# A change to a kernel

A Trainium2 kernel in raw Bass. Each change is traced through the code before it is run; then its result is given, and at the end why.

## The inputs

From the reference program:

~~~python
D_MODEL = 1024
BATCH = 1
SEQ = 256
DEPTH = 1
EPS = 1e-6
CHUNK = 128
SSD_INNER = D_MODEL
SSD_HEADDIM = 64
SSD_HEADS = SSD_INNER // SSD_HEADDIM
SSD_GROUPS = 2
SSD_STATE = 128
SSD_CONV = 4
SSD_CONV_DIM = SSD_INNER + 2 * SSD_GROUPS * SSD_STATE
LRU_WIDTH = D_MODEL
LRU_BLOCKS = 4
LRU_BLOCK = LRU_WIDTH // LRU_BLOCKS
LRU_CONV = 4
LRU_C = 8.0
RET_HEADS = 4
RET_QK_DIM = D_MODEL // (2 * RET_HEADS)
RET_V_DIM = D_MODEL // RET_HEADS
RET_WIDTH = RET_HEADS * RET_V_DIM
ROPE_BASE = 10000.0
FFN_DIM = 3 * D_MODEL
FFN_CONV = 3
N_BRANCHES = 3
IN_SPLITS = (SSD_INNER, SSD_CONV_DIM, SSD_HEADS, LRU_WIDTH, LRU_WIDTH,
             RET_HEADS * RET_QK_DIM, RET_HEADS * RET_QK_DIM, RET_WIDTH, RET_WIDTH,
             N_BRANCHES * D_MODEL)
IN_PROJ_DIM = sum(IN_SPLITS)
DEPTH_2 = 2
CTX_LEN = 256
GRID_W = 64
CONV_W = D_MODEL // 4
CONV_K = 31
MLSTM_DH = 64
MLSTM_W = D_MODEL // 4
MLSTM_HEADS = MLSTM_W // MLSTM_DH
MLSTM_CHUNK = 64
DIFF_DH = 64
Q_BLOCK = 128
def setup_inputs(seed=0):
    out = dict(first_inputs(seed))
    for name, value in second_inputs(seed + 1).items():
        if name != "x":
            out[name + "_2"] = value
    return out
def setup_inputs(seed=0):
    import zlib
    import numpy as np
    out = dict(_drawn_inputs(seed))
    spreads = {}
    factors = {'ssd_conv_b': 3.247,
     'ssd_norm': 4.365,
     'lru_b_a': 8.0,
     'lru_b_i': 8.0,
     'norm_ffn': 3.254,
     'ffn_conv_b': 4.229,
     'norm1_g_2': 5.349,
     'norm2_g_2': 4.538,
     'conv_b_2': 7.593,
     'conv_ln_g_2': 8.0,
     'conv_ln_b_2': 8.0,
     'mlstm_norm_g_2': 8.0,
     'diff_norm_g_2': 7.104,
     'final_g_2': 2.966}
    for name, (base, spread) in spreads.items():
        noise = np.random.default_rng([zlib.crc32(name.encode()), seed]).standard_normal(out[name].shape)
        drawn = base * np.exp(spread * noise) if base else spread * noise
        out[name] = jnp.asarray(drawn.astype(out[name].dtype))
    for name, factor in factors.items():
        out[name] = (out[name] * factor).astype(out[name].dtype)
    return out
~~~

## The kernel

This version passes the check below. Parts that the changes do not touch are left out, as marked.

~~~python
import math
from contextlib import ExitStack
import numpy as np
import concourse.bass as bass
from concourse import mybir
F32 = mybir.dt.float32
F32R = mybir.dt.float32r
U32 = mybir.dt.uint32
ALU = mybir.AluOpType
ACT = mybir.ActivationFunctionType
AX = mybir.AxisListType
P = 128
D = 1024
KT = D // P
T = 256
# ... lines 16 to 18 left out
NH = 4
# ... lines 20 to 24 left out
ML_H, ML_D = 4, 64
# ... lines 26 to 28 left out
LAYERS = 2
# ... lines 30 to 112 left out
    def take(self, *shape):
        n = int(np.prod(shape))
        assert self.at + n <= self.size, (self.at, n, self.size)
        ap = self.tensor[:, self.at:self.at + n]
        self.at += n
        if len(shape) == 2:
            return ap.rearrange("p (a b) -> p a b", b=shape[1])
        if len(shape) == 3:
            return ap.rearrange("p (a b c) -> p a b c", b=shape[1], c=shape[2])
        return ap
def linker(eng, sem):
    n = [0]
    def link(ins):
        n[0] += 1
        ins.then_inc(sem, 1)
        eng.wait_ge(sem, n[0])
    return link
def build(nc, x, smalls, consts, mix_tables, tables, axial, w_in1, w_lru, w_br, w_o1, w_f1, w_f2, ada, w_in2,
          w_out2, w_q2, keys2, peer_u, peer_v, lam, out):
    ctx = ExitStack()
    with ctx:
        def sb(name, shape):
            return ctx.enter_context(nc.sbuf_tensor(name, shape, F32))
# ... lines 136 to 140 left out
        ones = sb("ones", [P, P])
        eps = sb("eps", [P, 8])
        MODS = sb("MODS", [P, LAYERS, 48, 2])
# ... lines 144 to 146 left out
        X = sb("X", [P, KT, 2, T])
        H, H_r = pair_of("H", [P, KT, 2, T])
# ... lines 149 to 151 left out
        bank = [ctx.enter_context(nc.psum_tensor(f"bank{i}", [P, 512], F32)) for i in range(8)]
        w_ready = [ctx.enter_context(nc.semaphore(f"w_ready{i}")) for i in range(NS)]
        blocks_done = ctx.enter_context(nc.semaphore("blocks_done"))
        def cc(name):
            o, n = CONST[name]
            return CS[:, o:o + n]
        def sm(name):
            o, n = SMALL[name]
            return SM[:, o:o + n]
        def mx(name):
            o, n = MIX[name]
            return MT[:, o:o + n]
        ident = cc("ident")
        order = []
        order += [(w_in1, i) for i in range(85)]
        order += [(w_br, i) for i in range(24)]
        order += [(w_o1, i) for i in range(8)]
        order += [(w_f1, i) for i in range(48)]
# ... lines 170 to 176 stand in the diff
                order += [(peer_v[l], i) for i in range(NK)]
        issued = [0]
        used = [0]
        def stream(sp, count):
            end = min(used[0] + count + NS, len(order))
            n = issued[0]
            while n < end:
                w, i = order[n]
                run = 1
                while n + run < end and order[n + run][0] is w and order[n + run][1] == i + run:
                    run += 1
                if n >= NS and run >= 4 * NS:
                    times = run // NS
                    with sp.Fori(0, times) as it:
                        for u in range(NS):
                            sp.wait_ge(blocks_done, it * NS + (n + u - NS + 1))
                            sp.dma_start(ring[:, (n + u) % NS, :], w[it * NS + (i + u)]).then_inc(w_ready[(n + u) % NS], 16)
                    n += times * NS
                else:
                    if n >= NS:
                        sp.wait_ge(blocks_done, n - NS + 1)
# ... lines 198 to 203 left out
        def col(n, kt, width=P):
            return ring[:, n % NS, kt * width:(kt + 1) * width]
        def product(pe, n, out_ap, rhs, it=None):
            arrived(pe, n, it)
            for kt in range(KT):
                mm = pe.matmul(out_ap, col(n, kt), rhs(kt), start=(kt == 0), stop=(kt == KT - 1))
            mm.then_inc(blocks_done, 1)
        def high(act, n0, m, a_hi):
            arrived(act, n0 + m)
            if m >= NH:
                act.wait_ge(blocks_done, n0 + m - NH + 1)
            act.activation(ring_hi[:, m % NH, :], ring[:, (n0 + m) % NS, :], ACT.Copy).then_inc(a_hi, 1)
        def low(eng, n0, m, a_hi, lows, pre=0):
            slot = (n0 + m) % NS
            eng.wait_ge(a_hi, m + 1 - pre)
            eng.tensor_tensor(ring_lo[:, slot, :], ring[:, slot, :], ring_hi[:, m % NH, :].bitcast(F32),
                              ALU.subtract).then_inc(lows, 1)
        def product3(pe, n0, m, lows, o, x_hi, x_lo):
# ... lines 222 to 229 left out
            mm.then_inc(blocks_done, 1)
        class Phase:
            def __init__(self, *names):
                self.names = names
            def __enter__(self):
                self.sems = [nc.alloc_semaphore(n) for n in self.names]
                self.block = nc.Block()
                return (self.block.__enter__(), *self.sems)
            def __exit__(self, *e):
                self.block.__exit__(*e)
                for s in self.sems:
                    nc.gpsimd.sem_clear(s)
                    nc.release_semaphore(s)
# ... lines 243 to 246 left out
        def rms_phase(jobs, parts=None):
            n0 = used[0]
            with Phase("squares", "sums", "roots", "v_chain", "normed", "highs", "first_hi", "first_lo") as (
                    block, squares, sums, roots, v_chain, normed, highs, first_hi, first_lo):
                mark = A.at
                sq = A.take(2, KT, T)
                rs = A.take(2, T)
                @block.sync
                def _(sp):
                    stream(sp, 0)
                @block.scalar
                def _(act):
                    for j, (src, dst, gain, shift) in enumerate(jobs):
                        if j >= 2:
                            act.wait_ge(sums, j - 1)
                        for kt in range(KT):
                            act.activation(sq[:, j % 2, kt, :], src(kt), ACT.Square, scale=D ** -0.5).then_inc(squares, 1)
# ... lines 264 to 266 left out
                    for j in range(len(jobs)):
                        act.wait_ge(sums, j + 1)
                        act.activation(rs[:, j % 2, :], bank[j % 4][:, 0:T], ACT.Sqrt, bias=eps[:, 0:1]).then_inc(roots, 1)
                    for j, (src, dst, gain, shift) in enumerate(jobs):
                        if parts is None and shift is None:
                            continue
                        for kt in range(KT):
# ... lines 274 to 277 left out
                            else:
                                act.activation(into, dst(kt), ACT.Identity, bias=shift(kt)).then_inc(highs, 1)
                @block.tensor
                def _(pe):
                    for j in range(len(jobs)):
                        for kt in range(KT):
                            pe.wait_ge(squares, KT * j + kt + 1)
                            mm = pe.matmul(bank[j % 4][:, 0:T], ones[:, :], sq[:, j % 2, kt, :],
                                           start=(kt == 0), stop=(kt == KT - 1))
                        mm.then_inc(sums, 1)
                @block.vector
                def _(dve):
                    link = linker(dve, v_chain)
                    if parts is not None:
                        for m in range(NH):
                            low(dve, n0, m, first_hi, first_lo)
                    for j, (src, dst, gain, shift) in enumerate(jobs):
                        dve.wait_ge(roots, j + 1)
                        link(dve.reciprocal(rs[:, j % 2, :], rs[:, j % 2, :]))
                        for kt in range(KT):
                            dve.scalar_tensor_tensor(dst(kt), src(kt), gain(kt), rs[:, j % 2, :],
                                                     ALU.mult, ALU.mult).then_inc(normed, 1)
                        if parts is not None:
                            for kt in range(KT):
                                dve.wait_ge(highs, KT * j + kt + 1)
                                hi, lo = parts(j, kt)
                                if shift is None:
                                    dve.tensor_tensor(lo, dst(kt), hi.bitcast(F32), ALU.subtract)
                                else:
                                    dve.scalar_tensor_tensor(lo, dst(kt), shift(kt), hi.bitcast(F32), ALU.add, ALU.subtract)
                A.at = mark
        A = Space(arena, n_arena)
# ... lines 310 to 317 left out
        def column(name, first=0):
# ... lines 319 to 323 left out
        def part_high(act, gain, kt, made):
            act.activation(h_hi(kt), xl(kt), ACT.Copy, scale=gain(kt)).then_inc(made, 1)
        def part_low(dve, gain, kt, highs, made):
            dve.wait_ge(highs, kt + 1)
            dve.scalar_tensor_tensor(h_lo(kt), xl(kt), gain(kt), h_hi(kt).bitcast(F32), ALU.mult,
                                     ALU.subtract).then_inc(made, 1)
        def part_square(act, sq, kt, squares):
            act.activation(sq[:, kt, :], xl(kt), ACT.Square, scale=D ** -0.5).then_inc(squares, 1)
# ... lines 332 to 355 left out
        sq = A.take(KT, T)
        rs = A.take(T)
# ... lines 358 to 396 left out
        n0 = used[0]
        pieces = [(CS[:, :], consts)] + [(TB[:, c:c + 768], tables[:, c:c + 768]) for c in range(0, N_TABLE, 768)]
        pieces += [(MT[:, :], mix_tables[:, 0:512])]
        gain = column("norm_mix")
        side_ready = [ctx.enter_context(nc.semaphore(f"side_ready{i}")) for i in range(NSIDE)]
        with Phase("x_hi", "x_lo", "first_lo", "squares", "sums", "a_root", "by_act", "by_dve", "scaled", "a_chain", "v_chain",
# ... lines 403 to 414 left out
            sems = {"act": by_act, "dve": by_dve}
# ... lines 416 to 418 left out
            def _(sp):
# ... lines 420 to 425 left out
                sp.dma_start(X[:, :, 1, :], x[:, :, 1, :]).then_inc(x_in, 16)
# ... lines 427 to 441 left out
            def _(pe):
# ... lines 443 to 558 left out
                def lru_gates(o):
                    j = side_list.index(("lru", 0, o // 4 * 2))
                    pe.wait_ge(by_dve, 21)
# ... lines 562 to 636 left out
            def _(pool):
                pool.memset(cond, 0.0).then_inc(v_pad, 1)
                for b in range(NH, NI):
                    low(pool, n0, b, a_hi, p_lo)
            @block.vector
            def _(dve):
                link = linker(dve, v_chain)
                dve.memset(eps[:, :], EPS)
                dve.memset(ones[:, :], 1.0).then_inc(ones_made, 1)
# ... lines 646 to 656 left out
                def scale(b, rows=P):
                    dve.wait_ge(blocks_done, n0 + b + 1)
                    ps = bank[b % 3][0:rows, 0:T]
                    return dve.tensor_tensor(ps, ps, rs[0:rows], ALU.mult)
                def taps(b):
                    _, dst, i = kinds[b]
                    w, bias, nb = (("ssd_conv_w", "ssd_conv_b", 12) if dst is xbc else ("lru_conv_w", "lru_conv_b", 8))
# ... lines 664 to 672 left out
                    ins.then_inc(by_dve, 1)
# ... lines 674 to 736 left out
                def inverse(h):
                    dve.wait_ge(norm_ps, h + 1)
                    link(dve.tensor_scalar(rs_r[:, h, :], bank[4][:, 0:T], 1.0 / T, EPS, ALU.mult, ALU.add))
                    dve.reciprocal(rs_r[:, h, :], rs_r[:, h, :]).then_inc(v_inv, 1)
# ... lines 741 to 818 left out
                dve.tensor_scalar(dtT, bank[0][0:SSD_H, 0:T], sm("dt_bias")[0:SSD_H], None, ALU.add).then_inc(by_dve, 1)
                for b in range(1, NI):
                    if evac[b] == "dve":
                        taps(b)
                    else:
                        scale(b).then_inc(scaled, 1)
# ... lines 825 to 827 left out
                for i in range(24):
                    b, br, d = NI + i, (0, 2, 1)[i // 8], i % 8
                    dve.wait_ge(blocks_done, n0 + b + 1)
                    if i < 8:
                        dve.tensor_tensor(merged[:, d, :], bank[b % 3][:, 0:T], gates[:, br * 8 + d, :],
                                          ALU.mult).then_inc(by_dve, 1)
                    else:
                        dve.tensor_tensor(tm, bank[b % 3][:, 0:T], gates[:, br * 8 + d, :], ALU.mult).then_inc(by_dve, 1)
                        dve.wait_ge(by_dve, 21 + i + 1)
# ... lines 837 to 840 left out
            def _(act):
# ... lines 842 to 852 left out
                def soft_steps():
                    act.wait_ge(by_dve, 1)
# ... lines 855 to 859 left out
                def extras(b):
                    if b == 4:
                        soft_steps()
                    if b == 5:
                        act.activation(acsT, acsT, ACT.Ln, bias=1.0).then_inc(dt_soft, 1)
                        act.activation(sp_l[:, 0, :], sp_l[:, 0, :], ACT.Ln, bias=1.0).then_inc(a_sp, 1)
# ... lines 866 to 869 left out
                    for c in range(12):
                        if b == max(6 + c // 3, c + 3):
                            act.wait_ge(by_dve, c + 2)
# ... lines 873 to 883 left out
                    if 40 <= b < 48:
                        act.wait_ge(v_yz, b - 39)
                        act.activation(sq[:, b - 40, :], xbc[:, b - 40, :], ACT.Square, scale=D ** -0.5).then_inc(a_ysq, 1)
                    if 45 <= b < 49:
# ... lines 888 to 894 left out
                        act.activation(ysq[:, h % 2, :, :], y_ret[:, 2 * h:2 * h + 2, :], ACT.Square).then_inc(a_sq, 1)
                    if b == 52:
                        act.wait_ge(v_inv, RET_H)
                        act.activation(rs_r, rs_r, ACT.Sqrt).then_inc(a_rroot, RET_H)
                        act.wait_ge(ysum, 1)
                        act.activation(rs_ssd, bank[5][:, 0:T], ACT.Sqrt, bias=eps[:, 0:1]).then_inc(a_yroot, 1)
                    if LRU0 <= b < LRU0 + 8:
# ... lines 902 to 906 left out
                        act.activation(r_g[:, o, :], bank[5 + o % 2][:, 0:T], ACT.Sigmoid,
                                       bias=sm("lru_b_a")[:, o:o + 1]).then_inc(a_gates, 1)
                        act.activation(i_g[:, o, :], bank[5 + o % 2][:, T:2 * T], ACT.Sigmoid,
                                       bias=sm("lru_b_i")[:, o:o + 1]).then_inc(a_gates, 1)
                    if 66 <= b < 74:
# ... lines 912 to 917 left out
                        act.activation(u_t[:, o, :], r_g[:, o, :], ACT.Tanh, scale=sp_l[:, 1, o:o + 1]).then_inc(a_r, 1)
                    if b == NI:
                        act.wait_ge(a_r, 8)
                        for o in range(LRU_O):
                            act.activation(r_g[:, o, :], r_g[:, o, :], ACT.Exp, scale=sp_l[:, 2, o:o + 1]).then_inc(a_lexp, 1)
                    if b == NI + 5:
                        for o in range(LRU_O):
                            act.wait_ge(v_u2, o + 1)
                            act.activation(u_t[:, o, :], u_t[:, o, :], ACT.Sqrt).then_inc(a_sqrt, 1)
                for b in range(NI):
                    if b == 2:
                        act.wait_ge(sums, 1)
                        act.activation(rs, bank[4][:, 0:T], ACT.Sqrt, bias=eps[:, 0:1]).then_inc(a_root, 1)
# ... lines 931 to 941 left out
        def residual(n, rhs, gain=None, streams=(1,), kgroups=1, lambdas=False, parts=None, norm=None):
# ... lines 943 to 948 left out
            with Phase("by_dve", "lam_in", "v_chain", "v_lam", "a_lam", "x_hi", "x_lo", "first_hi", "first_lo",
                       "n_sq") as (
                    block, by_dve, lam_in, v_chain, v_lam, a_lam, x_hi, x_lo, first_hi, first_lo, n_sq):
                @block.sync
                def _(sp):
                    if lambdas:
                        for l in range(LAYERS):
                            sp.dma_start(lamt[:, l, :], lam[l]).then_inc(lam_in, 16)
                    stream(sp, n * kgroups)
                    if lambdas:
                        sp.wait_ge(lam_in, 16 * LAYERS)
                @block.scalar
                def _(act):
                    if lambdas:
                        act.wait_ge(v_lam, 1)
                        act.activation(lam2, lam2, ACT.Exp).then_inc(a_lam, 1)
                    if parts is not None:
                        for d in range(n):
                            act.wait_ge(by_dve, d + 1)
                            part_high(act, parts[0], d, x_hi)
                            part_square(act, parts[1], d, parts[2])
                            if d >= n - NH:
                                high(act, n0 + n, d - n + NH, first_hi)
                    if norm is not None:
                        s, sq = norm
                        for d in range(n):
                            act.wait_ge(by_dve, d * len(streams) + streams.index(s) + 1)
                            act.activation(sq[:, d, :], X[:, d, s, :], ACT.Square, scale=D ** -0.5).then_inc(n_sq, 1)
                            if d >= n - NH:
                                high(act, n0 + n, d - n + NH, first_hi)
                @block.tensor
                def _(pe):
                    def sum_norm(d):
                        pe.wait_ge(n_sq, d + 1)
                        pe.matmul(bank[7][:, 0:T], ones[:, :], norm[1][:, d, :], start=(d == 0), stop=(d == n - 1))
                    for d in range(n):
                        if d >= 4:
                            pe.wait_ge(by_dve, (d - 3) * len(streams))
                        for g in range(kgroups):
                            arrived(pe, n0 + d * kgroups + g)
                            for kt in range(KT):
                                mm = pe.matmul(bank[d % 4][:, 0:width], col(n0 + d * kgroups + g, kt),
                                               rhs(g * KT + kt), start=(g == 0 and kt == 0),
                                               stop=(g == kgroups - 1 and kt == KT - 1))
                            mm.then_inc(blocks_done, 1)
                        if norm is not None and d:
                            sum_norm(d - 1)
                    if norm is not None:
                        sum_norm(n - 1)
                @block.vector
                def _(dve):
                    if lambdas:
                        link = linker(dve, v_chain)
# ... lines 1002 to 1004 left out
                        dve.tensor_reduce(lam2.rearrange("p l a -> p (l a)"), prod, AX.X, ALU.add).then_inc(v_lam, 1)
                        for l in range(LAYERS):
                            for first, name in ((8, "norm1"), (32, "norm2")):
                                g = MODS[:, l, first:first + 8, :]
# ... lines 1009 to 1012 left out
                        for l in range(LAYERS):
                            nl = lambda_of(l)
                            link(dve.tensor_tensor(nl, lam2[:, l, 1:2], lam2[:, l, 0:1], ALU.subtract))
                            link(dve.tensor_scalar(nl, nl, -lambda_init(l), None, ALU.add))
                    for d in range(n):
                        dve.wait_ge(blocks_done, n0 + (d + 1) * kgroups)
                        for j, s in enumerate(streams):
                            ps = bank[d % 4][:, j * T:(j + 1) * T]
                            if gain is None:
                                dve.tensor_tensor(X[:, d, s, :], X[:, d, s, :], ps, ALU.add).then_inc(by_dve, 1)
                                if parts is not None and d:
                                    part_low(dve, parts[0], d - 1, x_hi, x_lo)
                            else:
                                dve.scalar_tensor_tensor(X[:, d, s, :], ps, gain(d, s), X[:, d, s, :], ALU.mult,
                                                         ALU.add).then_inc(by_dve, 1)
                        if norm is not None and d >= n - NH:
                            low(dve, n0 + n, d - n + NH, first_hi, first_lo)
                    if parts is not None:
                        part_low(dve, parts[0], n - 1, x_hi, x_lo)
                        for m in range(NH):
# ... lines 1033 to 1038 stand in the diff
            return eps[:, 1 + l:2 + l]
        A.at = mixer_mark
        sq = A.take(KT, T)
        rs = A.take(T)
        squares2 = ctx.enter_context(nc.semaphore("squares2"))
        residual(8, lambda kt: merged[:, kt, :], parts=(column("norm_ffn"), sq, squares2))
        A.at = 0
        f = A.take(FFN_T, T)
        n0 = used[0]
        with Phase("v_conv", "a_gelu", "by_dve", "v_chain", "a_hi", "p_lo", "sums", "a_root", "ctx_in") as (
                block, v_conv, a_gelu, by_dve, v_chain, a_hi, p_lo, sums, a_root, ctx_in):
            @block.sync
            def _(sp):
                stream(sp, 8)
                sp.dma_start(X[:, :, 0, :], x[:, :, 0, :]).then_inc(ctx_in, 16)
                stream(sp, 48)
                sp.wait_ge(ctx_in, 16)
            @block.tensor
            def _(pe):
                for b in range(48):
                    if b >= 6:
                        pe.wait_ge(by_dve if b % 2 else v_conv, (b - 6) // 2 + 1)
                    product3(pe, n0, b, p_lo, bank[b % 6][:, 0:T], h_hi, h_lo)
                    if b == 0:
                        sum_squares(pe, bank[6][:, 0:T], sq, squares2, sums)
            @block.gpsimd
            def _(pool):
                for b in range(NH, 48):
                    low(pool, n0, b, a_hi, p_lo, pre=NH)
            @block.scalar
            def _(act):
                for i in range(FFN_T):
                    if 2 * i + NH < 48:
                        high(act, n0, 2 * i + NH, a_hi)
                    if i == 0:
                        act.wait_ge(sums, 1)
                        act.activation(rs, bank[6][:, 0:T], ACT.Sqrt, bias=eps[:, 0:1]).then_inc(a_root, 1)
                        high(act, n0, NH + 1, a_hi)
                    act.wait_ge(v_conv, i + 1)
                    act.activation(f[:, i, :], f[:, i, :], ACT.Gelu_apprx_tanh).then_inc(a_gelu, 1)
                    if i and 2 * i + NH + 1 < 48:
                        high(act, n0, 2 * i + NH + 1, a_hi)
            @block.vector
            def _(dve):
                link = linker(dve, v_chain)
                def scale(b):
                    dve.wait_ge(blocks_done, n0 + b + 1)
                    ps = bank[b % 6][:, 0:T]
                    link(dve.tensor_tensor(ps, ps, rs, ALU.mult))
                def up(i):
                    scale(2 * i + 1)
                    dve.wait_ge(a_gelu, i + 1)
                    dve.tensor_tensor(f[:, i, :], f[:, i, :], bank[(2 * i + 1) % 6][:, 0:T], ALU.mult).then_inc(by_dve, 1)
                dve.wait_ge(a_root, 1)
                link(dve.reciprocal(rs, rs))
                for i in range(FFN_T):
                    y, ps = f[:, i, :], bank[2 * i % 6]
                    w = sm("ffn_conv_w")
                    scale(2 * i)
# ... lines 1098 to 1106 left out
        used[0] += 48
        residual(8, lambda kt: f[:, kt, :], kgroups=3, lambdas=True)
        A.at = 0
        rms_phase([(xl, xl, column("norm_final"), None)])
        for l in range(LAYERS):
            last = l == LAYERS - 1
            lam_init = lambda_init(l)
            streams = (1,) if last else (0, 1)
            t0 = T if last else 0
            A.at = 0
            mod = MODS[:, l, :, :]
# ... lines 1118 to 1120 left out
            def norm_jobs(gain, first, ss):
                return [((lambda kt, s=s: X[:, kt, s, :]), (lambda kt, s=s: H[:, kt, s, :]),
# ... lines 1123 to 1128 left out
            mix = A.take(8, 2 * T)
# ... lines 1130 to 1157 left out
            with Phase("by_act", "by_dve", "padded", "tables_in", "v_tap", "a_hi", "v_lo", "a_soft", "v_state", "a_en",
# ... lines 1159 to 1163 left out
                def _(sp):
                    sp.dma_start(MT, mix_tables).then_inc(tables_in, 16)
                    sp.dma_start(ax_t.rearrange("p a b -> p (a b)"), axial).then_inc(tables_in, 16)
                    stream(sp, 25)
                    sp.wait_ge(tables_in, 32)
                @block.gpsimd
                def _(pool):
                    pool.memset(Bt, 0.0)
                    pool.memset(Mx, 0.0)
                    pool.memset(on, 1.0).then_inc(padded, 1)
                    pool.memset(u_pad, 0.0).then_inc(padded, 1)
                    pool.memset(v_aug, 1.0).then_inc(padded, 1)
                @block.tensor
                def _(pe):
# ... lines 1178 to 1199 left out
                    for b in range(25):
                        evac_wait(pe, {"act": by_act, "dve": by_dve}, evac, b, 4)
# ... lines 1202 to 1227 left out
                def _(act):
# ... lines 1229 to 1238 left out
                    for b, (f, dst, i) in enumerate(kinds):
                        if 9 <= b < 15:
                            keep_values(b - 9)
                        if evac[b] == "act":
                            act.wait_ge(blocks_done, n0 + b + 1)
                            act.activation(dst[:, i, first_of(b):], bank[b % 4][:, first_of(b):], f,
                                           scale=ML_D ** -0.5 if dst is mk else 1.0).then_inc(by_act, 1)
                        if b + NH < 25:
                            high(act, n0, b + NH, a_hi)
                        if b == 0:
                            act.wait_ge(by_dve, 1)
                            link(act.activation(Lt, fg, ACT.Abs))
                            link(act.activation(Lt, Lt, ACT.Exp, scale=-1.0))
                            act.activation(Lt, Lt, ACT.Ln, bias=1.0).then_inc(a_soft, 1)
                        if b == 4:
                            act.wait_ge(v_state, 1)
                            act.activation(En, En, ACT.Exp, scale=-1.0).then_inc(a_en, 1)
                        if b == 21:
                            for i in range(2):
                                act.wait_ge(v_cent, i + 1)
                                act.activation(csq[:, i, t0:], acc[:, i, t0:], ACT.Square, scale=T ** -0.5).then_inc(a_csq, 1)
                        if b == 23:
                            act.wait_ge(var_ps, 1)
                            act.activation(crs[:, t0:], bank[4][:, t0:], ACT.Sqrt, bias=eps[:, 0:1]).then_inc(a_root, 1)
# ... lines 1263 to 1266 left out
                def _(dve):
                    link = linker(dve, v_chain)
                    gb = sm(f"gate_b{l}")
                    dve.wait_ge(blocks_done, n0 + 1)
                    dve.tensor_scalar(ig, bank[0][0:36, :], gb[0:36], None, ALU.add)
                    dve.tensor_scalar(fg, bank[0][64:100, :], gb[64:100], None, ALU.add).then_inc(by_dve, 1)
# ... lines 1273 to 1288 left out
                    for i in range(2):
                        low(dve, n0, NH + 1 + i, a_hi, v_lo, pre=NH)
                        dve.wait_ge(by_act, i + 1)
                        dve.wait_ge(blocks_done, n0 + 4 + i)
                        dve.tensor_tensor(u_pad[:, i, streams[0]:, CONV_K // 2:CONV_K // 2 + T],
                                          bank[3 - 3 * i][:, t0:].rearrange("p (s t) -> p s t", t=T),
                                          u_sig[:, i, t0:].rearrange("p (s t) -> p s t", t=T), ALU.mult).then_inc(by_dve, 1)
                    low(dve, n0, NH + 3, a_hi, v_lo, pre=NH)
                    dve.wait_ge(by_dve, 3)
# ... lines 1298 to 1385 left out
            with Phase("bc_ps", "sc_ps", "v_z", "a_w", "v_w", "pv_ps", "v_h", "v_chain", "v_hn", "ht_ps", "v_mean", "a_mean",
# ... lines 1387 to 1390 left out
                def _(sp):
                    stream(sp, 0)
                @block.tensor
                def _(pe):
                    def broadcast(h, d):
                        if h or d:
                            pe.wait_ge(v_z, 8 * h + 4 * d)
                        pe.matmul(bank[0][:, t0:], mx("selm")[32 * d:32 * d + 4, h * P:(h + 1) * P],
                                  Mx[32 * d:32 * d + 4, t0:], start=True, stop=True).then_inc(bc_ps, 1)
# ... lines 1400 to 1479 left out
                def _(act):
# ... lines 1481 to 1486 left out
                    def softmax(n):
# ... lines 1488 to 1490 left out
                        for s in range(2):
                            act.wait_ge(v_max, 2 * n + s + 1)
                            act.activation(E[:, n % 2, s, 0:nk], bank[4 + s][:, 0:nk], ACT.Exp,
                                           bias=stats[:, n % 2, s:s + 1], scale=0.125,
# ... lines 1495 to 1525 left out
                    act.activation(ms, ms, ACT.Sqrt).then_inc(a_mean, 1)
# ... lines 1527 to 1530 left out
                def _(dve):
# ... lines 1532 to 1574 left out
                    def maxima(n):
                        nk, st = keys_of(n), stats[:, n % 2, :]
                        for s in range(2):
                            dve.wait_ge(ds_ps, 2 * n + s + 1)
                            link(dve.tensor_reduce(st[:, 4 + s:5 + s], bank[4 + s][:, 0:nk], AX.X, ALU.max))
                            dve.tensor_scalar(st[:, s:s + 1], st[:, 4 + s:5 + s], -0.125, None, ALU.mult).then_inc(v_max, 1)
                    def shares(n):
# ... lines 1582 to 1585 left out
                        link(dve.reciprocal(st[:, 6:8], st[:, 2:4]))
# ... lines 1587 to 1627 left out
                    for tt in range(a, 4):
                        link(dve.tensor_tensor(wb[:, 0, tt, 0:T], hs[:, tt, :, :].rearrange("p h e -> p (h e)"),
                                               hs[:, tt, :, :].rearrange("p h e -> p (h e)"), ALU.mult))
                        link(dve.tensor_reduce(ms[:, 4 * tt:4 * tt + 4],
                                               wb[:, 0, tt, 0:T].rearrange("p (h e) -> p h e", e=ML_D), AX.X, ALU.add))
                    if a:
                        dve.memset(mean[:, 0:4 * a], 1.0)
                        link(dve.memset(dmean[:, 0:4 * a], 1.0))
                    dve.wait_ge(a_sq, N)
                    dve.tensor_scalar(dmean, dmean, EPS, None, ALU.add)
                    link(dve.tensor_scalar(mean, mean, 1.0 / ML_D, EPS, ALU.mult, ALU.add))
                    dve.reciprocal(ms, ms).then_inc(v_mean, 1)
                    dve.wait_ge(a_mean, 1)
                    dve.tensor_tensor(hv, hv, mv_.unsqueeze(2).to_broadcast([P, 4 * tall, ML_D]), ALU.mult).then_inc(v_hn, 1)
                    for tt in range(a, 4):
                        y = yd[:, tt, :].rearrange("p (h e) -> p h e", h=DF_H)
                        dve.tensor_tensor(y, y, dmean[:, 4 * tt:4 * tt + 4].unsqueeze(2).to_broadcast([P, DF_H, P]),
                                          ALU.mult).then_inc(v_yn, 1)
                    for b in range(2):
                        dve.wait_ge(ht_ps, b + 1)
                        dve.scalar_tensor_tensor(mix[:, 2 + b, t0:], bank[b][:, t0:], sm(f"ml_norm{l}"), mo[:, b, t0:],
                                                 ALU.mult, ALU.mult)
                    dve.wait_ge(ht_ps, 6)
# ... lines 1651 to 1663 stand in the diff
                S = A.take(NK, T)
                W_hi, W_lo = (nc.alloc_sbuf_tensor_at(f"w_{part}{l}{s}", [P, 4, T], F32R,
                                                      offset=arena_at + 4 * (A.at + i * 4 * T))
                              for i, part in enumerate(("high", "low")))
                hotA = A.take(2, 4, P)
                hotB = A.take(2, 4, P)
                late = A.take(4, T)
                flat = S.rearrange("p c t -> p (c t)")
                work = Space(flat[:, 64 * T:], 64 * T)
                qT = work.take(PEER_H, T)
                KK = work.take(PEER_H, NK)
                SC = [work.take(16, NK) for _ in range(TT)]
                S2 = work.take(16, NK)
                best, bidx = work.take(16, TOPK), work.take(16, TOPK)
                bidx_u = work.take(16, TOPK).bitcast(U32)
                pos_u = work.take(PEER_H, TOPK).bitcast(U32)
# ... lines 1680 to 1686 left out
                rs = R[:, 0, :]
                wts = SM[:, 0:T]
                n0 = used[0]
# ... lines 1690 to 1696 left out
                with Phase("keys_in", "by_q", "s_ps", "a_s", "v_read", "v_diff", "a_e", "v_found", "t_ps", "a_t",
# ... lines 1698 to 1705 left out
                    def _(sp):
                        sp.dma_start(KK.rearrange("p a b -> p (a b)"), keys2[l]).then_inc(keys_in, 16)
                        stream(sp, 8 + 2 * NK)
                        sp.wait_ge(keys_in, 16)
                    @block.gpsimd
                    def _(pool):
                        def low(m, it=None):
                            pool.wait_ge(a_hi, turns(it, m + 1 - NH))
                            slot = (n0 + m) % NS
                            pool.tensor_tensor(ring_lo[:, slot, :], ring[:, slot, :], ring_hi[:, m % NH, :].bitcast(F32),
                                               ALU.subtract).then_inc(p_lo, 1)
                        with pool.Fori(0, 4) as it:
                            for m in range(NH, NH + 12):
                                low(m, it)
                        for m in range(NH + 48, u0 + C0):
                            low(m)
                    @block.tensor
                    def _(pe):
                        def parts_of(m, o):
# ... lines 1725 to 1730 left out
                            mm.then_inc(blocks_done, 1)
# ... lines 1732 to 1765 left out
                        def down(c, it=None):
# ... lines 1767 to 1780 left out
                            mm.then_inc(blocks_done, 1)
                        if first:
                            for kt in range(KT):
                                k = slice(kt * P, (kt + 1) * P)
                                pe.wait_ge(n_low, kt + 1)
                                for b in range(4):
# ... lines 1787 to 1790 left out
                                    if kt == KT - 1:
                                        mm.then_inc(blocks_done, 1)
# ... lines 1793 to 1840 left out
                    def _(act):
                        def high(m, it=None):
                            arrived(act, n0 + m, None if it is None else it * (12 // NS))
                            if m >= NH:
                                act.wait_ge(blocks_done, turns(it, n0 + m - NH + 1))
                            act.activation(ring_hi[:, m % NH, :], ring[:, (n0 + m) % NS, :], ACT.Copy).then_inc(a_hi, 1)
                        def gelu(c, it=None):
                            act.wait_ge(blocks_done, turns(it, n0 + u0 + c + 1))
# ... lines 1849 to 1864 left out
                        if first:
                            act.activation(rs, bank[7][:, 0:T], ACT.Sqrt, bias=eps[:, 0:1]).then_inc(n_root, 1)
                            for kt in range(KT):
                                act.wait_ge(n_normed, kt + 1)
                                act.activation(x_hi_[:, kt, :], H[:, kt, s, :], ACT.Identity,
                                               bias=mod[:, 24 + kt, s:s + 1]).then_inc(n_high, 1)
                        for b in range(8):
                            act.wait_ge(blocks_done, n0 + b + 1)
# ... lines 1873 to 1892 left out
                        def gelu_late(c):
                            t = 4 * built(c)
                            act.wait_ge(blocks_done, n0 + u0 + c + 1)
# ... lines 1896 to 1908 left out
                        def weights(c, it=None):
                            if it is not None or c >= 4:
                                act.wait_ge(blocks_done, turns(it, n0 + v0 + c - 3))
# ... lines 1912 to 1923 left out
                        def early_act(k):
                            if ahead and k < KT:
                                act.activation(S[:, k, :], X[:, k, e, :], ACT.Square, scale=D ** -0.5).then_inc(e_sq, 1)
                            if ahead and k == 14:
                                act.wait_ge(e_sum, 1)
                                act.activation(S[:, KT, :], bank[4][:, 0:T], ACT.Sqrt, bias=eps[:, 0:1]).then_inc(e_root, 1)
                            if ahead and 15 <= k < 19:
                                for kt in (2 * k - 30, 2 * k - 29):
                                    act.wait_ge(e_norm, kt + 1)
                                    act.activation(H_r[:, kt, 1 - e, :], H[:, kt, e, :], ACT.Identity,
                                                   bias=mod[:, 24 + kt, e:e + 1]).then_inc(e_high, 1)
# ... lines 1935 to 1955 left out
                    def _(dve):
# ... lines 1957 to 1979 left out
                        def part(kt):
                            dve.wait_ge(n_high, kt + 1)
                            dve.scalar_tensor_tensor(x_lo_[:, kt, :], H[:, kt, s, :], mod[:, 24 + kt, s:s + 1],
                                                     x_hi_[:, kt, :].bitcast(F32), ALU.add, ALU.subtract).then_inc(n_low, 1)
# ... lines 1984 to 1992 left out
                        for n in range(TT):
# ... lines 1994 to 2011 left out
                            dve.tensor_tensor(t, t, zsum[:, 1, :].unsqueeze(2).to_broadcast([P, PEER_H, TOPK]),
                                              ALU.subtract).then_inc(v_diff, 1)
# ... lines 2014 to 2048 left out
                        def low_up(c):
# ... lines 2050 to 2052 left out
                            dve.tensor_tensor(ring_lo[:, slot, :], ring[:, slot, :], ring_hi[:, m % NH, :].bitcast(F32),
                                              ALU.subtract).then_inc(v_ulo, 1)
                        def split(c, it=None):
                            if it is not None or c >= 4:
                                dve.wait_ge(blocks_done, turns(it, n0 + v0 + c - 3))
                            w = S[:, c, :] if it is None else S[:, bass.ds(it * 12 + c, 1), :].rearrange("p a t -> p (a t)")
                            dve.wait_ge(a_whi, turns(it, c + 1))
                            dve.tensor_tensor(W_lo[:, c % 4, :], w, W_hi[:, c % 4, :].bitcast(F32),
                                              ALU.subtract).then_inc(v_w, 1)
                        def low(c, it=None):
                            m = v0 + c
                            dve.wait_ge(a_hi, turns(it, m + 1 - NH))
                            slot = (n0 + m) % NS
                            dve.tensor_tensor(ring_lo[:, slot, :], ring[:, slot, :], ring_hi[:, m % NH, :].bitcast(F32),
                                              ALU.subtract).then_inc(v_lo, 1)
# ... lines 2068 to 2129 left out
                    def _(sp):
                        stream(sp, 0)
                    @block.scalar
                    def _(act):
                        for c in range(2):
                            for t in range(TT):
                                act.activation(y_tok[:, t, c * 512:(c + 1) * 512], bank[2 * t + c][:, :],
                                               ACT.Copy).then_inc(a_y, 1)
                        if ahead:
                            high(act, n0, NH - 1, first_hi)
                        if last:
                            for kt in range(KT):
                                act.wait_ge(v_x, kt + 1)
                                act.activation(y_sq[:, kt, :], X[:, kt, s, :], ACT.Square, scale=D ** -0.5).then_inc(y_squares, 1)
                    @block.gpsimd
                    def _(pool):
                        if ahead:
                            low(pool, n0, NH - 1, first_hi, first_lo, pre=NH - 1)
                    @block.tensor
                    def _(pe):
                        for b in range(8):
                            pe.wait_ge(a_y, 2 * (b // 4) + 2)
                            if b >= 4:
                                pe.wait_ge(v_x, b - 3)
                            for t in range(TT):
                                mm = pe.transpose(bank[4 + b % 4][:, t * P:(t + 1) * P], y_tok[:, t, b * P:(b + 1) * P], ident)
                            mm.then_inc(t_ps, 1)
                        if last:
                            for kt in range(KT):
                                pe.wait_ge(y_squares, kt + 1)
                                pe.matmul(bank[0][:, 0:T], ones[:, :], y_sq[:, kt, :], start=(kt == 0), stop=(kt == KT - 1))
                    @block.vector
                    def _(dve):
                        for b in range(8):
                            dve.wait_ge(t_ps, b + 1)
                            dve.scalar_tensor_tensor(X[:, b, s, :], bank[4 + b % 4][:, 0:T], mod[:, 40 + b, s:s + 1],
                                                     X[:, b, s, :], ALU.mult, ALU.add).then_inc(v_x, 1)
        A.at = 0
        rs = A.take(T)
        with Phase("f_root", "f_chain", "f_normed", "stored") as (block, f_root, f_chain, f_normed, stored):
            @block.scalar
            def _(act):
                act.activation(rs, bank[0][:, 0:T], ACT.Sqrt, bias=eps[:, 0:1]).then_inc(f_root, 1)
            @block.vector
            def _(dve):
                link = linker(dve, f_chain)
                dve.wait_ge(f_root, 1)
                link(dve.reciprocal(rs, rs))
                for kt in range(KT):
                    dve.scalar_tensor_tensor(hl(kt), xl(kt), sm("final_g")[:, kt:kt + 1], rs,
                                             ALU.mult, ALU.mult).then_inc(f_normed, 1)
            @block.sync
            def _(sp):
                for g in range(2):
                    sp.wait_ge(f_normed, 4 * g + 4)
                    sp.dma_start(out[:, 4 * g:4 * g + 4, :], H[:, 4 * g:4 * g + 4, 1, :]).then_inc(stored, 16)
                sp.wait_ge(stored, 32)
# ... lines 2187 to 2196 left out
def lay_out(i):
# ... lines 2198 to 2236 left out
    for l in range(LAYERS):
# ... lines 2238 to 2257 left out
        order = [w[:, a:b] for a, b in ((256, 512), (0, 256), (1024, 1280), (2576, 3088), (1552, 2064), (2064, 2576),
# ... lines 2259 to 2283 left out
~~~

## The check

Each version is built for the chip and then run in the instruction-level simulator with its race detector on. The run must end, and the outputs must be finite and agree with the reference within bounds. A version can fail by a data race, a semaphore race, a deadlock, NaN or inf, wrong values, a read of memory that it has not written, or a refusal by the build. The simulator fills memory that was never written with NaN and refuses most reads of bytes that still belong to an earlier tile. The race detector takes semaphore waits and drains, with what follows from them, as order. Queue order serves between TensorE's matmuls and transposes, except in the row-tile case below; on another engine it does not order a compute instruction's write after an earlier compute instruction's read, whatever the distance. It also counts as data races, when nothing orders them, two engines on one PSUM bank and 32-partition quadrant, reads included; two matmuls from different row tiles of one tiling mode into one bank and quadrant; and two Pool instructions in which different Q7 cores both read or both write the same 16 partitions, the cores being counted from each operand's start partition. A wait on an engine's compute instruction covers its earlier compute instructions. Most reads of SBUF or PSUM bytes last written under another tensor's name are refused, padding included.

## Change 1, to the kernel above

~~~diff
--- before.py
+++ after.py
@@ -170,7 +170,8 @@
         order += [(w_f2, i) for i in range(24)]
         for l in range(LAYERS):
             order += [(w_in2[l], i) for i in range(25)]
-            order += [(w_out2[l], i) for i in range(8)]
+            for _ in range(2 if l == 0 else 1):
+                order += [(w_out2[l], i) for i in range(8)]
             for _ in range(2 if l == 0 else 1):
                 order += [(w_q2[l], i) for i in range(8)]
                 order += [(peer_u[l], i) for i in range(NK)]
@@ -1033,6 +1034,60 @@
                             low(dve, n0 + n, m, first_hi, first_lo)
             used[0] += n * kgroups
             A.at = mark
+        def output_both(mix, sq, rs, mod):
+            n0 = used[0]
+            steps = [(s, d) for s in range(2) for d in range(KT)]
+            with Phase("by_dve", "c_sq", "c_sum", "c_root", "c_chain", "c_normed", "c_high", "first_hi", "first_lo") as (
+                    block, by_dve, c_sq, c_sum, c_root, c_chain, c_normed, c_high, first_hi, first_lo):
+                @block.sync
+                def _(sp):
+                    stream(sp, 16)
+                @block.tensor
+                def _(pe):
+                    for i, (s, d) in enumerate(steps):
+                        if i >= 4:
+                            pe.wait_ge(by_dve, i - 3)
+                        product(pe, n0 + i, bank[i % 4][:, 0:T], lambda kt: mix[:, kt, s * T:(s + 1) * T])
+                        if 1 <= i <= KT:
+                            pe.wait_ge(c_sq, i)
+                            mm = pe.matmul(bank[7][:, 0:T], ones[:, :], sq[:, i - 1, :], start=(i == 1), stop=(i == KT))
+                            if i == KT:
+                                mm.then_inc(c_sum, 1)
+                @block.scalar
+                def _(act):
+                    for d in range(KT):
+                        act.wait_ge(by_dve, d + 1)
+                        act.activation(sq[:, d, :], X[:, d, 0, :], ACT.Square, scale=D ** -0.5).then_inc(c_sq, 1)
+                    act.wait_ge(c_sum, 1)
+                    act.activation(rs, bank[7][:, 0:T], ACT.Sqrt, bias=eps[:, 0:1]).then_inc(c_root, 1)
+                    for kt in range(KT):
+                        act.wait_ge(c_normed, kt + 1)
+                        act.activation(H_r[:, kt, 1, :], H[:, kt, 0, :], ACT.Identity, bias=mod[:, 24 + kt, 0:1]).then_inc(c_high, 1)
+                    for m in range(NH):
+                        high(act, n0 + 16, m, first_hi)
+                @block.vector
+                def _(dve):
+                    link = linker(dve, c_chain)
+                    for i, (s, d) in enumerate(steps):
+                        dve.wait_ge(blocks_done, n0 + i + 1)
+                        dve.scalar_tensor_tensor(X[:, d, s, :], bank[i % 4][:, 0:T], mod[:, 16 + d, s:s + 1], X[:, d, s, :],
+                                                 ALU.mult, ALU.add).then_inc(by_dve, 1)
+                        if i == 9:
+                            dve.wait_ge(c_root, 1)
+                            link(dve.reciprocal(rs, rs))
+                        if 10 <= i < 14:
+                            for kt in (2 * i - 20, 2 * i - 19):
+                                dve.scalar_tensor_tensor(H[:, kt, 0, :], X[:, kt, 0, :], mod[:, 32 + kt, 0:1], rs,
+                                                         ALU.mult, ALU.mult).then_inc(c_normed, 1)
+                        if 11 <= i < 15:
+                            for kt in (2 * i - 22, 2 * i - 21):
+                                dve.wait_ge(c_high, kt + 1)
+                                dve.scalar_tensor_tensor(H_r[:, kt, 0, :], H[:, kt, 0, :], mod[:, 24 + kt, 0:1],
+                                                         H_r[:, kt, 1, :].bitcast(F32), ALU.add, ALU.subtract)
+                        if i >= 14:
+                            for m in (2 * i - 28, 2 * i - 27):
+                                low(dve, n0 + 16, m, first_hi, first_lo)
+            used[0] += 16
         def lambda_init(l):
             return 0.8 - 0.6 * math.exp(-0.3 * l)
         def lambda_of(l):
@@ -1651,13 +1706,16 @@
                     dve.tensor_scalar(mix[:, 7, t0:], bank[7][:, t0:], dg, None, ALU.mult)
             A.at = mix_mark
             sq = A.take(KT, T)
-            residual(8, lambda kt: mix[:, kt, t0:], gain=lambda d, s: mod[:, 16 + d, s:s + 1], streams=streams,
-                     norm=(streams[0], sq))
+            if last:
+                residual(8, lambda kt: mix[:, kt, t0:], gain=lambda d, s: mod[:, 16 + d, s:s + 1], streams=streams,
+                         norm=(streams[0], sq))
+            else:
+                output_both(mix, sq, A.take(T), mod)
             A.at = layer_mark
             for s in streams:
                 A.at = 0
                 x_hi_, x_lo_ = H_r[:, :, 1 - s, :], H_r[:, :, s, :]
-                first = s == streams[0]
+                first = last
                 ahead = s + 1 < 2 and s != streams[-1]
                 e = s + 1
                 R = A.take(2, T)
~~~

### Trace

1. The hunks, in order.
   - `order`: layer 0 gets `w_out2[0]` twice (16 entries), layer 1 still 8.
   - New `output_both`: 16 steps over (s, d), banks 0 to 3 columns 0:256, bank 7, buffers `sq`, `rs`, X, H, H_r, ring_hi and ring_lo, and nine phase semaphores.
   - Call site: layer 1 keeps `residual`; layer 0 calls `output_both(mix, sq, A.take(T), mod)`.
   - `first = last` replaces `first = s == streams[0]`.

2. Does the weight stream stay aligned with its consumers? Layer 0 consumes `n0 + i` for i = 0..15, then `used[0] += 16`; `order` has 16 entries there, followed by `w_q2[0]`. Entries 0..7 are `w_out2[0]` blocks 0..7, and 8..15 repeat them. Step i = 8 is (s=1, d=0) and reads entry 8, which is block 0. Layer 1 has 8 entries and `residual(8, ...)`. The run search stops at the repeat, because index 0 is not 7+1. The counts agree.

3. Do the later loops tolerate an n0 shifted by 8? Slots are `(n0 + m) % NS` and the loop period is 12, with `it * (12 // NS)` as the turn. Layer 1 already starts its expert blocks at a different offset: 25 + 8 blocks plus two passes of 8 + 2*NK lie between. The body of `arrived` is left out, but it receives the absolute n. Nothing printed depends on a fixed residue.

4. Do the products order themselves on PSUM? PE at i = 4 waits `by_dve` 1, the evacuation of bank 0 by step 0. At i = 9 it waits 6, meaning step 5, which read bank 1. At i = 15 it waits 12, meaning step 11 and bank 3. DVE reads bank i%4 only after `blocks_done` reaches n0+i+1. While DVE reads one bank, PE may write only the other three among banks 0 to 3, or bank 7. The engines never meet in a bank.

5. Does the interleaved accumulation in bank 7 survive? Its matmuls at i = 1..8 have `start=(i == 1)` and `stop=(i == KT)`. The Trainium skill's PSUM page says a first matmul clears bits only in its own 2 KiB bank, so products opening in banks 0 to 3 leave bank 7 alone. ACT reads it after `c_sum`, placed on the matmul at i = 8, and no later instruction of this phase writes bank 7.

6. Can PE, ACT and DVE lock at the start or middle?
   - i = 1: PE waits `c_sq` 1; ACT needs `by_dve` 1; DVE step 0 needs product 0, already issued.
   - i = 8: PE waits `c_sq` 8; ACT needs `by_dve` 8; DVE step 7 needs product 7, issued.
   - DVE at i = 9 first does its update, reaching `by_dve` 10, then waits `c_root`. That needs the matmul at i = 8, reached after product 8, which waited only for 5.
   No cycle appears there.

7. Middle trips on DVE. At i = 10, kt = 0,1 are normed; at i = 11, kt = 2,3 are normed and the low parts of 0,1 wait `c_high` 1 and 2. ACT raises those after `c_normed` 1 and 2, given at i = 10. At i = 13 the norm covers 6,7, and at i = 14 the low parts are 6,7. All eight are covered once.

8. Is the DVE read of X[:, kt, 0, :] after its own write ordered? The writes are steps 0..7. ACT waits `by_dve` 8, PE waits `c_sq` 8, ACT waits `c_sum`, and DVE waits `c_root`. The chain covers every write. The reciprocal is linked, so `rs` is settled before i = 10.

9. Is writing H_r[:, kt, 0, :] over H[:, kt, 0, :] safe? ACT reads that H slice and then increments `c_high`; DVE waits `c_high` kt+1 before overwriting. That wait also covers DVE's own norm write through `c_normed`. Only the same instruction reads H there afterwards.
   The names match: the norm is written and read as H, the high part as H_r. The printed `part` uses this same in-place form, with `x_lo_` equal to H_r[:, :, s, :].

10. Tail: i = 14 handles `low` for m = 0,1 and i = 15 handles m = 2,3. ACT reaches `high` after `c_normed` 8, given at i = 13. `arrived(act, n0+16+m)` needs the DMA of that block, which waits at most for `blocks_done` n0+16+m-NS+1. For m = 3 that is n0+20-NS, within the 16 products when NS is at least 4. NS itself is on a left-out line, but the four-block preparation in `residual` asks the same bound.
    Could product 15 hang on DVE being in `low` at i = 14? It waits `by_dve` 12, and DVE has already given 15. `stream(sp, 16)` issues up to used+16+NS, so the q blocks are included.

11. Does `first = False` match what layer 0's stream 0 now has? There `x_hi_` is H_r[:, :, 1, :] and `x_lo_` is H_r[:, :, 0, :]; `output_both` leaves exactly those. Printed `if first` branches make the root, the high parts and the low-paced first products; the other branch already runs for s = 1. Four q blocks are prepared here, as in the `ahead` handover, whose last is `high(act, n0, NH - 1, first_hi)`. Part of the not-first branch is left out, so any dependence there on earlier arena content cannot be read.
    For l = 1, `first` is True for its sole stream, and `residual` still makes bank 7 and the squares. For s = 1 of layer 0 it was False before too.

12. Are the values right? Gate `mod[:, 16 + d, s:s + 1]` is the old gain. Norm gain 32+kt follows the norm2 columns `first = 32` in the lambda phase, and shift 24+kt matches `part`. The lambda in `product` is consumed at once, so s is current; `mix[:, kt, s*T:(s+1)*T]` matches the old 512-wide rhs with t0 = 0.

13. Space and initialisation: `rs` adds 256 columns after `sq` at `mix_mark`; `take` asserts the size, and the expert phase's S alone takes NK*T columns from the same arena. ACT writes `rs` before DVE reads it, and `sq` slices are written before PE reads them. Both scalar_tensor_tensor forms take [P,1] scalars and at most one PSUM input.

14. Weighing: no printed line leaves a hole. The riskiest access is the in-place low write to H_r[:, kt, 0, :] beside ACT's read of H; `dve.wait_ge(c_high, kt + 1)` closes it. The remaining doubt is the unseen not-first branch for stream 0. The forecast is that the version passes.

Verdict before the run: it passes the check (chance of passing: 84 in 100).

### Result

The version passed the check. It also gave the right result on a Trainium2 chip.

## Why change 1 passed

A near version deadlocked:

~~~text
DeadlockException: Deadlock detected!
simulate(): machine quiescent with 23 timeline(s) still parked — deadlock:
  core 0 I-10744: parked on SemWait { wait: SyncWait { sync_type: semaphore, id: 131, ant_name: Some("c_normed"), wait_mode: sem_ge_imm, wait_value: Some(7), wait_reg: None }, receive_overhead_ns: 8 }
  core 0 I-10801: parked on SemWait { wait: SyncWait { sync_type: semaphore, id: 133, ant_name: Some("first_hi"), wait_mode: sem_ge_imm, wait_value: Some(1), wait_reg: None }, receive_overhead_ns: 7 }
[cut]
~~~

From that version to this one:

~~~diff
--- before.py
+++ after.py
@@ -1085,6 +1085,7 @@
                                 dve.scalar_tensor_tensor(H_r[:, kt, 0, :], H[:, kt, 0, :], mod[:, 24 + kt, 0:1],
                                                          H_r[:, kt, 1, :].bitcast(F32), ALU.add, ALU.subtract)
-                        if i >= 12:
-                            low(dve, n0 + 16, i - 12, first_hi, first_lo)
+                        if i >= 14:
+                            for m in (2 * i - 28, 2 * i - 27):
+                                low(dve, n0 + 16, m, first_hi, first_lo)
             used[0] += 16
         def lambda_init(l):
~~~

The easiest place to break is the hand-over at the end of `output_both`, where the vector and scalar queues wait on each other. ACT runs `act.wait_ge(c_normed, kt + 1)` for all eight kt before any `high(act, n0 + 16, m, first_hi)`. DVE raises `c_normed` by two per step under `if 10 <= i < 14`, so it holds 6 after i = 12 and 8 after i = 13.

The near version called `low` from `if i >= 12`. At i = 12 DVE waited `first_hi` 1, while ACT waited `c_normed` 7, which only i = 13 gives. The message shows these two waits: I-10744 on `c_normed` 7 and I-10801 on `first_hi` 1, likely ACT's norm loop and DVE's first `low`.

`if i >= 14:` with `for m in (2 * i - 28, 2 * i - 27)` puts all four `low` calls after `c_normed` 8. By then `by_dve` is 15, while PE's last product needs 12, so PE is not held either. The rule comes from the code: a wait blocks everything later on its queue, so the increments that lead to it must stand earlier.

The trace in hindsight. The forecast was right. Step 10 decided it: "given at i = 13" is exactly the count that the near version missed, and steps 6 and 7 supply the rest of the wait order.

Step 13 says "Both scalar_tensor_tensor forms"; `output_both` has three: the X update, the norm into H, and the low part into H_r. Each takes a [P,1] `mod` scalar and at most one PSUM input, so its conclusion stands.

Step 3 assumed, without the body of `arrived`, that the shifted n0 is harmless. Step 10's bound used the unseen NS, and step 11 left part of the not-first branch open. The pass in the simulator, and the right result on the chip, settle these doubts for this configuration.

To carry over. When work preparing the next phase is interleaved into a loop that also feeds the other engine, count the semaphore value reached at the trip of the first new wait, and check that the other engine can get through its whole earlier wait loop on that value.
